# A change to a kernel

A Trainium2 kernel in raw Bass. Each change is traced through the code before it is run; then its result is given, and at the end why.

## The inputs

From the reference program:

~~~python
D_MODEL = 1024
BATCH = 1
SEQ = 512
DEPTH = 2
DEC_BATCH = 8
DEC_SEQ = 1
PAST_LEN = 4096
PAGE_SIZE = 128
N_BRANCH = 4
BR_WIDTH = D_MODEL // N_BRANCH
HEAD_DIM = 64
N_HEADS = BR_WIDTH // HEAD_DIM
RW_H = N_HEADS
RET_H = N_HEADS
GDN_H = N_HEADS
HG_H = N_HEADS
RW_LORA_W = D_MODEL // 16
RW_LORA_A = D_MODEL // 16
RW_LORA_G = D_MODEL // 8
RW_COLS = 3 * BR_WIDTH + RW_LORA_W + RW_LORA_A + RW_LORA_G
RW_GN_EPS = 64e-5
RET_COLS = 4 * BR_WIDTH
ROPE_BASE = 10000.0
GDN_CONV = 4
GDN_CONV_CH = 3 * BR_WIDTH
GDN_COLS = 4 * BR_WIDTH + 2 * GDN_H
HG_COLS = 4 * BR_WIDTH
GATE_COLS = N_BRANCH * D_MODEL
OFF_RET = RW_COLS
OFF_GDN = OFF_RET + RET_COLS
OFF_HG = OFF_GDN + GDN_COLS
OFF_GATE = OFF_HG + HG_COLS
IN_COLS = OFF_GATE + GATE_COLS
D_FF = ((8 * D_MODEL + 3 * 256 - 1) // (3 * 256)) * 256
CHUNK = 64
NORM_EPS = 1e-6
kernel_name = 'hybrid_rwkv7_retnet_gdn_hgrn2_step'
~~~

The reference program's inputs, by name, type and shape:

~~~text
x_prompt: float32 [1, 512, 1024]
x_sample: float32 [8, 1, 1024]
c_prompt: float32 [1, 1024]
c_sample: float32 [8, 1024]
state_rwkv: float32 [2, 8, 4, 64, 64]
state_rwkv_shift: float32 [2, 8, 1, 1024]
state_ret: float32 [2, 8, 4, 64, 64]
state_gdn: float32 [2, 8, 4, 64, 64]
state_gdn_conv: float32 [2, 8, 3, 768]
state_hgrn: float32 [2, 8, 4, 64, 64]
ada_w: float32 [2, 1024, 6144]
ada_b: float32 [2, 6144]
norm_mix_w: float32 [2, 1024]
w_in: float32 [2, 1024, 8200]
rw_mu: float32 [2, 1024]
rw_w0: float32 [2, 256]
rw_w2: float32 [2, 64, 256]
rw_a0: float32 [2, 256]
rw_a2: float32 [2, 64, 256]
rw_g2: float32 [2, 128, 256]
rw_k_k: float32 [2, 256]
rw_k_a: float32 [2, 256]
rw_r_k: float32 [2, 4, 64]
rw_ln_w: float32 [2, 256]
rw_ln_b: float32 [2, 256]
gdn_conv_w: float32 [2, 4, 768]
gdn_a_log: float32 [2, 4]
gdn_dt_bias: float32 [2, 4]
gdn_norm_w: float32 [2, 64]
hg_lb_logits: float32 [2, 256]
hg_norm_w: float32 [2, 256]
w_branch: float32 [2, 4, 256, 1024]
w_out: float32 [2, 1024, 1024]
norm_ffn_w: float32 [2, 1024]
w_gate_up: float32 [2, 1024, 5632]
w_down: float32 [2, 2816, 1024]
final_norm_w: float32 [1024]
~~~

## The kernel

This version passes the check below. Parts that the changes do not touch are left out, as marked.

~~~python
from contextlib import ExitStack
import numpy as np
import concourse.bass as bass
from concourse import mybir
F32 = mybir.dt.float32
F32R = mybir.dt.float32r
U8 = mybir.dt.uint8
ALU = mybir.AluOpType
ACT = mybir.ActivationFunctionType
AX_X = mybir.AxisListType.X
P128 = 128
D = 1024
KT = D // P128
SEQ, DEC = 512, 8
TT = SEQ + DEC
HALF = TT // 2
DEPTH = 2
HD = 64
CH = 128
BLK = 32
SBLK = BLK // 2
NC = SEQ // CH
D_FF = 2816
FT = D_FF // P128
# ... lines 25 to 30 stand in the diff
NEXP = -float(np.exp(-0.5))
def columns(*named):
    at, out = 0, {}
    for name, n in named:
        out[name] = (at, n)
        at += n
    return out, at
PARAMS, NPARAM = columns(
# ... lines 39 to 41 left out
CONSTS, NCONST = columns(
    ("ident", 128), ("ones", 128), ("blocks", 128), ("rot", 128), ("row0", 128), ("row64", 128), ("incl", 128),
# ... lines 44 to 46 left out
N_RET = 4 * CH + 2 * CH + 2 * CH
N_ADA = 6 * KT
N_ADA_FIRST = 2 * KT
# ... lines 50 to 52 left out
FILL, FILL_SHORT, FILL_CHUNK = 30, 0, 8
PARTS = (("lo", "hi"), ("hi", "lo"), ("hi", "hi"))
PARTS_BESIDE = {HG: 4, RW: 2, GD: 0, RT: 2}
DIAGONAL = 5
# ... lines 57 to 63 stand in the diff
STAGES = {n: len(x) for n, x in IDLE.items()}
def plan_layer():
    def gates(n):
        return [("gate", n, m) for m in range(KT)]
# ... lines 68 to 78 left out
    beside = {HG: project(RW), RW: gates(HG) + project(GD), GD: gates(RW) + project(RT), RT: gates(GD)}
    beside = {n: with_modulation(n, tasks) for n, tasks in beside.items()}
    plan = project(HG)
# ... lines 82 to 110 left out
def build(nc, xt, wall, wbranch, wsmall, params, lora, cond, consts, masks, rope, rettab, logits, fnorm, shift,
# ... lines 112 to 114 left out
    with ctx:
        def sb(name, shape, dt=F32):
            return ctx.enter_context(nc.sbuf_tensor(name, shape, dt))
# ... lines 118 to 122 left out
        def placed(name, at, shape, dt=F32):
# ... lines 124 to 136 left out
        H_hi = sb("H_hi", [P128, KT, TT], F32R)
        w_hi = sb("w_hi", [P128, 2, 8, P128], F32R)
        X = sb("X", [P128, KT, TT])
        MG = X
        Y = sb("Y", [P128, 2, TT])
        WB = sb("WB", [P128, 2, 2, 2, P128])
        wsm = placed("wsm", at_pj + n_h, [P128, 8, 64])
        wsm_hi, wsm_lo = (sb(n, [P128, 8, 64], F32R) for n in ("wsm_hi", "wsm_lo"))
# ... lines 145 to 151 stand in the diff
        CSK = CS[:, 0:KT * NMOD].rearrange("p (k n) -> p k n", k=KT)
        PICK = sb("PICK", [P128, NMOD])
        MOD = sb("MOD", [P128, N_ADA, NMOD])
        LB = sb("LB", [P128, DEPTH, 2])
        lb = sb("lb", [P128, 2])
        lbc = sb("lbc", [P128, 2])
        FN = sb("FN", [P128, KT])
        SHI = sb("SHI", [P128, 8, DEC])
        SHO = sb("SHO", [P128, 8, NMOD])
        CVI = sb("CVI", [P128, 6, 3, DEC])
        CVO = sb("CVO", [P128, 6, 3, NMOD])
        mark = sb("mark", [4, 1])
        HALVES = sb("HALVES", [P128, 2])
        NA = sb("NA", [4, 1])
        GC = sb("GC", [P128, 2, NC, 2])
        CD = sb("CD", [P128, 2, NC])
        EM = sb("EM", [P128, 2, NC])
        EC = sb("EC", [P128, 2, NC])
# ... lines 170 to 174 left out
        WK = arena[:, 0:at_tok].rearrange("p (w t i) -> p w t i", w=NSLOT, t=2)
        TK = arena[:, at_tok:at_scores].rearrange("p (w c t i) -> p w c t i", w=3, c=NC, t=2)
        SCF = arena[:, at_scores:at_scores + 4096]
# ... lines 178 to 182 left out
        SD = GRF[:, 0:1024].rearrange("p (b v) -> p b v", v=HD)
        RHS, U, ST = GRF[:, 1024:1280], GRF[:, 1280:1536], GRF[:, 1536:1792].rearrange("p (t i) -> p t i", t=2)
        TA = SCF[:, 0:1024].rearrange("p (b v) -> p b v", v=HD)
        TB = SCF[:, 1024:2048].rearrange("p (b v) -> p b v", v=HD)
        ROPE = WK[:, 5]
        RTB = WK[:, 7].rearrange("p t i -> p (t i)")[:, 0:N_RET]
        mx = ctx.enter_context(nc.psum_tensor("mx", [P128, 4, 512], F32))
        gm = ctx.enter_context(nc.psum_tensor("gm", [P128, 2, 2, 512], F32))
        quad = mx[:, :, 0:HALF]
        flat = mx.rearrange("p b x -> p (b x)")
        unit8 = mx[:, 0:2, :].rearrange("p e (x i) -> p (e x) i", x=4)
        unit8b = mx[:, 2:4, :].rearrange("p e (x i) -> p (e x) i", x=4)
        tok4 = [mx[:, 2 * j:2 * j + 2, :].rearrange("p t (c i) -> p t c i", c=NC) for j in range(2)]
        dec2 = [mx[:, 2 * j:2 * j + 2, :].rearrange("p k (b v) -> p (k b) v", v=HD) for j in range(2)]
# ... lines 197 to 202 stand in the diff
        def par(name, i=0, n=1):
            a = PARAMS[name][0]
            return PR[:, a + i:a + i + n]
        def half_of(lv):
            return slice(256 * (lv % 2), 256 * (lv % 2) + 256)
        def q4(x):
# ... lines 209 to 214 stand in the diff
            return x.unsqueeze(1).to_broadcast([P128, n, P128])
        def matrices(x):
            return x.rearrange("p t i -> p (t i)")[:, 0:1024].rearrange("p (u i) -> p u i", u=8)
        def halves(x, lv, late):
            return x.rearrange("p u (n h i) -> p u n h i", h=2, i=1 << lv)[:, :, :, late, :]
        def packed(x, lv):
            return x.rearrange("p u (n i) -> p u n i", i=1 << lv)
        def dec(x):
            return x[:, :, SEQ:TT]
        def di(i):
            return DI[:, i, :].rearrange("p (t b) -> p t b", t=2)
        def dib(i):
            return DI[:, i, :].unsqueeze(2).to_broadcast([P128, 16, HD])
        INV, INVT = (WK[:, 7].rearrange("p t i -> p (t i)")[:, a:a + 512].rearrange("p (u i) -> p u i", i=BLK)
                     for a in (0, 512))
        COLUMNS = {n: WK[:, w].rearrange("p t i -> p (t i)") for n, w in ((RW, 5), (GD, 4))}
        DECAY = WK[:, 2].rearrange("p t i -> p (t i)")[:, 0:512].rearrange("p (u i) -> p u i", i=BLK)
        ROWS, COLS = SCF[:, 0:1024], SCF[:, 1024:2048]
        AD = {n: [room[:, j, 0:N_COND] for j in range(2)] for n, room in
              ((HG, WK[:, 7]), (RW, PJ[:, 1, 0:2]), (GD, PJ[:, 0, 4:6]), (RT, WK[:, 4]))}
        i64b = cst("i64").unsqueeze(1).to_broadcast([P128, 16, HD])
        def pj(n, j):
            return PJ[:, n % 2, 2 * j:2 * j + 2, :]
        layer_sems = {}
        for name in ["weights_used", "wb_loaded0", "wb_loaded1", "gemm_done", "evac0", "evac1", "gate_used", "gate_ready",
# ... lines 240 to 246 stand in the diff
        weights_used, wb_loaded = s["weights_used"], [s["wb_loaded0"], s["wb_loaded1"]]
        gemm_done, evac = s["gemm_done"], [s["evac0"], s["evac1"]]
        gate_used, gate_ready = s["gate_used"], s["gate_ready"]
        mix_done_v, mix_done_a = s["mix_done_v"], s["mix_done_a"]
        operands_v, operands_a = s["operands_v"], s["operands_a"]
        for_scalar, for_vector = s["for_scalar"], s["for_vector"]
        vector_step, scalar_step = s["vector_step"], s["scalar_step"]
        small_loaded, state_free, state_loaded = s["small_loaded"], s["state_free"], s["state_loaded"]
# ... lines 255 to 260 stand in the diff
        nums = sorted(x.num for x in s.values())
        assert nums == list(range(nums[0], nums[0] + len(nums)))
        init_loaded, init_step, init_act, final_add, final_act, final_sq, final_sum, final_rs, final_y, y_stored = (
            ctx.enter_context(nc.semaphore(n)) for n in
# ... lines 265 to 271 left out
        MKF = SCF[:, 0:(LEVELS + 1) * P128].rearrange("p (l i) -> p l i", l=LEVELS + 1)
        with nc.Block() as blk:
            @blk.sync
            def _(sp):
                for dst, src in ((X[:, :, :], xt), (CN[:, :], consts), (MKF, masks), (CI, cond),
# ... lines 277 to 280 left out
            def _(dve):
                count = Count()
                def step(ins):
# ... lines 284 to 290 stand in the diff
                for l in range(DEPTH):
                    step(dve.tensor_tensor(LE[:, l, :], LG[:, l, :], top, ALU.subtract))
                dve.wait_ge(init_act, 2)
# ... lines 294 to 298 left out
                step(dve.tensor_reduce(WK[:, 3, 0, 0:8].rearrange("p (h q) -> p q h", h=2),
                                       cst("ident").rearrange("p (q h x) -> p q h x", h=2, x=SBLK), AX_X, ALU.add))
                step(dve.tensor_reduce(HALVES[:, :], WK[:, 3, 0, 0:8].rearrange("p (h q) -> p h q", h=2), AX_X, ALU.add))
                for l in range(1, DEPTH):
                    step(dve.tensor_tensor(LE[:, l, :], LE[:, l, :], total, ALU.mult))
                    step(dve.tensor_tensor(LB[:, l, :], LB[:, l - 1, :], LE[:, l, :], ALU.add))
                step(dve.memset(CS[:, :], 0.0))
                step(dve.tensor_tensor(CSK, CI, CG, ALU.mult))
                step(dve.tensor_reduce(PICK[:, :], cst("ident").rearrange("p (c n) -> p n c", c=4)[:, 0:NMOD, :], AX_X, ALU.add))
            @blk.scalar
            def _(act):
                act.wait_ge(init_loaded, 96)
                act.activation(CG, CI, ACT.Sigmoid).then_inc(init_act, 1)
                act.wait_ge(init_step, 2 * DEPTH + 1)
                act.activation(LE, LE, ACT.Exp).then_inc(init_act, 1)
        nc.all_engine_barrier()
        with nc.Fori(0, DEPTH) as layer:
# ... lines 316 to 351 left out
            consumer, at = [-1] * N_ADA_FIRST, []
# ... lines 353 to 372 left out
            def _(sp):
# ... lines 374 to 389 left out
                for kind, n, m in plan:
                    if kind == "proj" and (n, m) == (HG, 4):
                        sp.dma_start(xsave, X[:, :, :]).then_inc(x_saved, 16)
# ... lines 393 to 404 left out
                while i < N_WALL:
                    load_tile(i)
                    i += 1
# ... lines 408 to 413 stand in the diff
                pool.tensor_tensor(wsm_lo[:, :, :], wsm[:, :, :], wsm_hi[:, :, :].bitcast(F32), ALU.subtract
                                   ).then_inc(beta_split, 1)
                scalar_made = 0
                for j, (i, _) in enumerate(splits):
                    for jx in range(max(0, j - 2), j):
                        if jx in pool_sums and (jx == j - 2 or i - RING < len(consumer) and consumer[i - RING] > at[jx]):
# ... lines 420 to 424 left out
                    if j in on_scalar:
                        scalar_made += 1
                        pool.wait_ge(hi_made, scalar_made)
                    else:
                        pool.tensor_tensor(hi, ring[:, i % RING], zero, ALU.add).then_inc(pool_step, 1)
                        pool.wait_ge(pool_step, j + 1 - scalar_made)
                    pool.tensor_tensor(ring_lo[:, i % RING], ring[:, i % RING], hi.bitcast(F32), ALU.subtract
                                       ).then_inc(parts_ready, 1)
            @blk.tensor
            def _(pe):
                count = Count()
                used = [0, 0]
                def operands(most=FILL, sem=operands_v):
                    fill(most)
                    pe.wait_ge(sem, count.next(sem))
# ... lines 440 to 450 left out
                def split_tile():
                    i = used[0]
                    used[0] += 1
                    pe.wait_ge(parts_ready, count.next(parts_ready))
# ... lines 455 to 470 left out
                def beta():
                    pe.wait_ge(beta_split, 2)
# ... lines 473 to 543 left out
                def feature_sums():
# ... lines 545 to 547 left out
                    ins.then_inc(mix_done_a, 1)
# ... lines 549 to 554 left out
                def head_sums(src):
                    return over_pair(lambda t: cst("blocks"), lambda t: src[:, t, :])
                def to_tokens(j, src):
                    for t in range(2):
                        for c in range(NC):
                            ins = pe.transpose(mx[:, 2 * j + t, CH * c:CH * (c + 1)], src[:, t, CH * c:CH * (c + 1)],
                                               cst("ident"))
                    return ins
                def scores(j, cp, kk, qq):
                    for t in range(2):
                        for ci in range(2):
                            for e in range(2):
                                c = slice(CH * (2 * cp + ci), CH * (2 * cp + ci + 1))
                                r = slice(HD * e, HD * (e + 1))
                                x = CH * (2 * t + ci)
# ... lines 570 to 575 stand in the diff
                            for b in range(CH // BLK):
                                for e in range(2):
                                    s = slice(CH * c + BLK * b, CH * c + BLK * (b + 1))
                                    r = slice(HD * e, HD * (e + 1))
                                    x = 1280 + BLK * ((2 * e + t) * NC + c)
                                    ins = pe.matmul(flat[BLK * b:BLK * (b + 1), x:x + BLK], kk[r, t, s], qq[r, t, s],
                                                    start=True, stop=True)
                    return ins
                def inverse(cp):
                    def blocks():
                        for u in range(8):
                            for a in (0, 2 * BLK):
                                yield u, u // 2 * NC + 2 * cp + u % 2, slice(a, a + BLK), slice(a + BLK, a + 2 * BLK)
                    operands(FILL_SHORT)
                    for u, m, i, j in blocks():
                        ins = pe.matmul(mx[j, 0, BLK * u:BLK * (u + 1)], LT[i, u, j], INV[i, m, :], start=True, stop=True)
                    ins.then_inc(mix_done_a, 1)
                    operands(FILL_SHORT, operands_a)
                    for u, m, i, j in blocks():
                        ins = pe.matmul(mx[i, 1, BLK * u:BLK * (u + 1)], PRODUCT[j, u, 0:BLK], INVT[j, m, :],
                                        start=True, stop=True)
                        if i.start == 0:
                            ins = pe.matmul(mx[j, 2, BLK * u:BLK * (u + 1)], INVT[j, m, :], PRODUCT[j, u, 0:BLK],
                                            start=True, stop=True)
                    ins.then_inc(mix_done_v, 1)
                    yield
                    top, low = slice(0, 2 * BLK), slice(2 * BLK, 4 * BLK)
                    operands(FILL_SHORT)
                    for u in range(8):
                        ins = pe.matmul(mx[low, 3, HD * u:HD * (u + 1)], LT[top, u, low], TOP[top, u, :], start=True, stop=True)
                    ins.then_inc(mix_done_a, 1)
                    operands(FILL_SHORT, operands_a)
                    for u in range(8):
                        ins = pe.matmul(mx[top, 0, HD * u:HD * (u + 1)], PRODUCT[low, u, :], MT[low, u, low],
                                        start=True, stop=True)
                    ins.then_inc(mix_done_v, 1)
                    yield
                def chunk(n, c, qin, ain):
                    cs = slice(CH * c, CH * (c + 1))
                    heads = [(t, e, (e * 2 + t) * 2 + c % 2, HD * (2 * t + e)) for t in range(2) for e in range(2)]
# ... lines 616 to 621 stand in the diff
                            ins = pe.matmul(mx[:, 0, f:f + HD], ain[:, t, cs], state[:, t, HD * e:HD * (e + 1)],
                                            start=True, stop=n == GD)
                            if n == RW:
                                ins = pe.matmul(mx[:, 0, f:f + HD], AK[:, u, :], Vh[:, f:f + HD],
                                                start=False, stop=True)
                        ins.then_inc(mix_done_v, 1)
                        operands(FILL_CHUNK)
                        for t, e, u, f in heads:
                            ins = pe.matmul(mx[:, 1, f:f + HD], MT[:, u, :], RHS[:, f:f + HD], start=True, stop=True)
                        ins.then_inc(mix_done_v, 1)
                        operands(FILL_CHUNK)
                    if c % 2:
                        pe.wait_ge(operands_a, count.next(operands_a))
                    for t in range(2):
                        o = mx[:, 3, P128 * t:P128 * (t + 1)]
                        if n != GD:
                            ins = pe.matmul(o, K[:, t, :], V[:, t, :], start=True, stop=n != RW)
                        if n in (RW, GD):
                            ins = pe.matmul(o, B[:, t, :], U[:, P128 * t:P128 * (t + 1)], start=n == GD, stop=True)
                    ins.then_inc(mix_done_v, 1)
                    for t in range(2):
                        for tt, e, u, f in heads:
                            if tt != t:
# ... lines 645 to 651 stand in the diff
                                          skip_group_check=True)
                        ins = pe.matmul(mx[:, 2, P128 * t:P128 * (t + 1)], state[:, t, :], qin[:, t, cs], start=False,
                                        stop=True, skip_group_check=True)
                    ins.then_inc(mix_done_a, 1)
                    if c % 2:
                        operands(FILL_SHORT, operands_a)
                def samples(n):
                    operands()
                    for j in ([0, 1] if n in (RW, GD) else [1]):
                        for k in range(2):
                            x = (TA, TB)[j][:, 8 * k:8 * k + 8, :].rearrange("p b v -> p (b v)")
                            ins = pe.matmul(mx[:, 2 * j + k, :], cst("blocks"), x, start=True, stop=True)
                    ins.then_inc(mix_done_v, 1)
                    yield
                    operands()
                    for k in range(2):
                        x = TA[:, 8 * k:8 * k + 8, :].rearrange("p b v -> p (b v)")
                        ins = pe.matmul(mx[:, k, :], cst("blocks"), x, start=True, stop=True)
                    ins.then_inc(mix_done_v, 1)
                    yield
                def rms_out():
                    operands()
                    head_sums(WK[:, 1]).then_inc(mix_done_a, 1)
                    yield
                    yield
                def hgrn():
                    yield
                    yield
                    yield
                    yield
                    operands()
# ... lines 683 to 699 stand in the diff
                    yield
                    yield
                    yield
                    for k, t in ((0, 6), (1, 6), (2, 7)):
                        operands(FILL, operands_a)
                        over_pair(lambda tt: LO[:, k, P128 * tt:P128 * (tt + 1)],
                                  lambda tt: PJ[:, 1, t, :]).then_inc(mix_done_a, 1)
                    yield
                    operands()
                    head_sums(WK[:, 4]).then_inc(mix_done_a, 1)
                    yield
                    operands()
                    head_sums(WK[:, 4]).then_inc(mix_done_v, 1)
                    yield
                    yield
                    operands()
                    to_tokens(0, pj(RW, 2))
                    to_tokens(1, pj(RW, 1)).then_inc(mix_done_v, 1)
                    operands()
                    to_tokens(0, WK[:, 1]).then_inc(mix_done_v, 1)
                    diagonal_scores(WK[:, 1], WK[:, 0]).then_inc(mix_done_v, 1)
# ... lines 721 to 723 left out
                    for cp in range(2):
                        operands()
                        scores(0, cp, pj(RW, 1), WK[:, 6])
                        scores(1, cp, WK[:, 1], WK[:, 6]).then_inc(mix_done_v, 1)
# ... lines 728 to 730 left out
                        scores(1, cp, WK[:, 1], WK[:, 0]).then_inc(mix_done_v, 1)
# ... lines 732 to 738 left out
                    head_sums(WK[:, 3]).then_inc(mix_done_v, 1)
                    yield
                    operands()
                    head_sums(WK[:, 0]).then_inc(mix_done_a, 1)
                    yield
                    yield
                def gdn():
                    for _ in range(6):
                        yield
                    for _ in range(2):
                        operands()
                        head_sums(WK[:, 0]).then_inc(mix_done_a, 1)
                        yield
                    operands()
                    over_pair(lambda t: CN[0:4, CONSTS["sel"][0] + P128 * t:CONSTS["sel"][0] + P128 * (t + 1)],
                              lambda t: AB[0:4, :]).then_inc(mix_done_v, 1)
                    operands()
                    over_pair(lambda t: CN[32:36, CONSTS["sel"][0] + P128 * t:CONSTS["sel"][0] + P128 * (t + 1)],
                              lambda t: AB[32:36, :]).then_inc(mix_done_v, 1)
# ... lines 758 to 761 left out
                    to_tokens(1, WK[:, 4]).then_inc(mix_done_v, 1)
# ... lines 763 to 769 left out
                    ins.then_inc(mix_done_v, 1)
# ... lines 771 to 776 left out
                    diagonal_scores(pj(GD, 1), WK[:, 1]).then_inc(mix_done_v, 1)
# ... lines 778 to 780 left out
                    for cp in range(2):
# ... lines 782 to 786 left out
                        ins.then_inc(mix_done_v, 1)
# ... lines 788 to 790 left out
                        scores(1, cp, pj(GD, 1), WK[:, 1]).then_inc(mix_done_v, 1)
# ... lines 792 to 798 left out
                def retention():
                    for j in range(2):
                        operands()
                        over_pair(lambda t: cst("rot"), lambda t: pj(RT, j)[:, t, :]).then_inc(mix_done_v, 1)
# ... lines 803 to 805 left out
                    to_tokens(1, WK[:, 3]).then_inc(mix_done_v, 1)
                    yield
                    for cp in range(2):
                        operands()
                        scores(0, cp, pj(RT, 1), pj(RT, 0)).then_inc(mix_done_v, 1)
# ... lines 811 to 858 left out
            def _(act):
                count = Count()
                g = [0]
                def step(ins, sem=scalar_step):
                    ins.then_inc(sem, 1)
                    act.wait_ge(sem, count.next(sem))
                def from_vector():
                    act.wait_ge(for_scalar, count.next(for_scalar))
                def products():
                    act.wait_ge(mix_done_a, count.next(mix_done_a))
                def rsqrt(out, src, scale, eps, sem=for_vector):
                    step(act.activation(out, src, ACT.Ln, scale=scale, bias=cst(eps)))
                    step(act.activation(out, out, ACT.Exp, scale=-0.5), sem)
# ... lines 872 to 877 left out
                def take_modulation(n, m):
                    src, done = large_done(N_COND)
                    act.activation(AD[n][m // ADA_STEP % 2], src[:, 0, :], ACT.Copy).then_inc(done, 1)
# ... lines 881 to 890 left out
                def round_weights():
# ... lines 892 to 895 left out
                    if j < len(splits):
                        wait_for_tile(act, j)
                        act.activation(w_hi[:, j % 2], ring[:, splits[j][0] % RING], ACT.Copy).then_inc(hi_made, 1)
# ... lines 899 to 915 left out
                def take_chunk(c, out):
                    products()
                    step(act.activation(out[:, :, CH * c:CH * (c + 1)],
                                        mx[:, 2, 0:256].rearrange("p (t i) -> p t i", t=2), ACT.Copy), operands_a)
                def inverse():
                    products()
                    for a, sem in ((BLK, scalar_step), (3 * BLK, operands_a)):
                        r = slice(a, a + BLK)
                        step(act.activation(PRODUCT[r, :, 0:BLK], mx[r, 0, 0:8 * BLK].rearrange("p (u i) -> p u i", u=8),
                                            ACT.Copy), sem)
# ... lines 926 to 939 left out
                def hgrn():
# ... lines 941 to 944 left out
                    step(act.activation(WK[:, 0], pj(HG, 0), ACT.Sigmoid))
                    step(act.activation(WK[:, 1], x, ACT.Abs))
                    step(act.activation(WK[:, 1], WK[:, 1], ACT.Exp, scale=-1.0))
                    step(act.activation(WK[:, 1], WK[:, 1], ACT.Ln, bias=cst("one")), for_vector)
                    yield
                    from_vector()
                    step(act.activation(WK[:, 1], WK[:, 2], ACT.Exp))
                    step(act.activation(WK[:, 3], WK[:, 3], ACT.Exp), for_vector)
                    yield
                    from_vector()
                    step(act.activation(WK[:, 1], WK[:, 1], ACT.Ln), for_vector)
                    yield
                    from_vector()
                    step(act.activation(di(0), dec(WK[:, 1]), ACT.Exp))
                    step(act.activation(WK[:, 2, :, 0:SEQ], WK[:, 0, :, 0:SEQ], ACT.Exp))
# ... lines 960 to 975 stand in the diff
                    act.wait_ge(rows_ready, 1)
                    act.dma_start(of_layer(shift_out).rearrange("l p k n -> (l p) k n"), SHO[:, :, :]
                                  ).then_inc(rows_stored, 16)
                    step(act.activation(MT, units(cst("zero").to_broadcast([P128, P128])), ACT.Copy))
# ... lines 980 to 982 left out
                    from_vector()
# ... lines 984 to 991 left out
                    step(act.activation(q4(WK[:, 2]), quad, ACT.Copy), for_vector)
# ... lines 993 to 1097 left out
                for x, (kind, n, m) in enumerate(plan):
# ... lines 1099 to 1104 left out
                    elif kind == "proj":
                        src, done = large_done()
                        act.activation(h2(PJ[:, n % 2, m, :]), src, ACT.Copy).then_inc(done, 1)
                    elif kind == "beta":
                        src, done = large_done()
                        act.activation(h2(AB[:, :]), src[0:64], ACT.Copy).then_inc(done, 1)
# ... lines 1111 to 1123 left out
                for k in range(0, KT, 2):
                    act.wait_ge(x_ready, k + 2)
                    act.dma_start(X[:, k:k + 2, :], xsave[:, k:k + 2, :]).then_inc(x_loaded[k // 2], 16)
# ... lines 1127 to 1155 left out
            def _(dve):
                count = Count()
                g = [0]
                tt, ts, stt = dve.tensor_tensor, dve.tensor_scalar, dve.scalar_tensor_tensor
                MUL, ADD, SUB = ALU.mult, ALU.add, ALU.subtract
                p = slice(0, SEQ)
                def step(ins, sem=vector_step):
                    ins.then_inc(sem, 1)
                    dve.wait_ge(sem, count.next(sem))
                def issue(ins, sem=vector_step):
                    ins.then_inc(sem, 1)
                    count.next(sem)
                def from_scalar():
                    dve.wait_ge(for_vector, count.next(for_vector))
                def products():
                    dve.wait_ge(mix_done_v, count.next(mix_done_v))
# ... lines 1172 to 1201 left out
                def cumulate(out, src):
                    for t in range(2):
                        for c in range(NC):
                            cs = slice(CH * c, CH * (c + 1))
# ... lines 1206 to 1211 left out
                def take_tokens(which, j, sem=vector_step):
                    step(dve.tensor_copy(TK[:, which].rearrange("p c t i -> p t c i"), tok4[j]), sem)
                def diagonal_inverse(n, blocks, sem):
# ... lines 1215 to 1227 left out
                    step(dve.transpose(ROWS, blocks.rearrange("p u i -> p i u").unsqueeze(2).to_broadcast(
                        [P128, BLK, 2, 4 * NC])), sem)
# ... lines 1230 to 1283 left out
                def chunk(n, c):
                    if n == RW:
                        for t in range(2):
                            step(ts((SM, SN)[c % 2][:, t, :], S[:, t, :], EM[:, t, c:c + 1], None, MUL),
                                 (vector_step, operands_v)[t])
                        now, then = S, S
                    else:
                        now, then = ((S, SM), (SM, S))[c % 2]
                    if n in (RW, GD):
                        products()
                        if n == RW:
                            step(ts(RHS, mx[:, 0, 0:256], -1.0, None, MUL), operands_v)
                        else:
                            step(tt(RHS, TK[:, 0, c].rearrange("p t i -> p (t i)"), mx[:, 0, 0:256], SUB), operands_v)
                        products()
                        step(dve.tensor_copy(U, mx[:, 1, 0:256]), operands_v)
                    products()
                    x = mx[:, 3, 0:256].rearrange("p (t i) -> p t i", t=2)
                    if n == RW:
                        for t in range(2):
                            (issue, step)[t](stt(ST[:, t, :], x[:, t, :], EC[:, t, c:c + 1], two_heads, MUL, MUL))
                    else:
                        step(tt(ST, x, two_heads.unsqueeze(1).to_broadcast([P128, 2, P128]), MUL))
                    sem = operands_v if c == 1 or (c == 0 and n != RW) or (c == 2 and n != RW) else vector_step
                    issue(stt(then[:, 0, :], now[:, 0, :], CD[:, 0, c:c + 1], ST[:, 0, :], MUL, ADD))
                    step(stt(then[:, 1, :], now[:, 1, :], CD[:, 1, c:c + 1], ST[:, 1, :], MUL, ADD),
                         sem)
# ... lines 1311 to 1329 left out
                def into_y(ins, last):
                    step(ins, branch_ready if last else vector_step)
                def free_y():
                    dve.wait_ge(gemm_done, g[0])
                def rms_out(n, out, weight):
                    step(tt(WK[:, 1], out, out, MUL), operands_v)
                    yield
                    from_scalar()
                    step(tt(out, out, WK[:, 1], MUL))
                    if n != HG:
                        step(tt(pj(n, 3), pj(n, 3), WK[:, 2], MUL))
                    free_y()
                    if weight is None:
                        into_y(tt(Y[:, :, :], out, pj(n, 3), MUL), True)
                    else:
# ... lines 1345 to 1364 stand in the diff
                    from_scalar()
                    step(tt(q, q, WK[:, 0], MUL))
                    step(stt(WK[:, 2], k, 0.0, WK[:, 1], ALU.min, SUB))
                    step(tt(WK[:, 3], WK[:, 2], k, SUB), for_scalar)
                    yield
                    from_scalar()
# ... lines 1371 to 1374 left out
                    step(ts(WK[:, 1], WK[:, 1], 1e-19, None, ALU.max), for_scalar)
                    yield
                    from_scalar()
# ... lines 1378 to 1380 left out
                    step(to_end(WK[:, 3], WK[:, 0]), for_scalar)
                    yield
                    for i, x in ((1, q), (2, k), (3, v)):
                        issue(dve.tensor_copy(di(i), dec(x)))
                    yield
                    from_scalar()
                    step(dve.tensor_copy(CD[:, :, :], chunked(WK[:, 2])[:, :, :, CH - 1]))
                    step(tt(WK[:, 2, :, p], WK[:, 2, :, p], q[:, :, p], MUL))
# ... lines 1389 to 1417 stand in the diff
                    P = PJ[:, 1]
                    r, k, v = pj(RW, 0), pj(RW, 1), pj(RW, 2)
                    projected(RW)
                    step(dve.tensor_copy(SHO[:, :, 0:1], P[:, :, SEQ - 1:SEQ]))
                    step(dve.tensor_copy(SHO[:, :, 1:], P[:, :, SEQ:TT]), rows_ready)
                    for j in range(4):
                        x, d = pj(RW, j), WK[:, 6]
                        step(tt(d[:, :, 1:SEQ], x[:, :, 0:SEQ - 1], x[:, :, 1:SEQ], SUB))
                        step(ts(d[:, :, 0:1], x[:, :, 0:1], -1.0, None, MUL))
                        step(tt(dec(d), SHI[:, 2 * j:2 * j + 2, :], dec(x), SUB))
                        for t in range(2):
                            step(stt(x[:, t, :], d[:, t, :], par("mu", 2 * j + t), x[:, t, :], MUL, ADD),
                                 for_scalar if (j, t) == (3, 1) else vector_step)
# ... lines 1431 to 1645 left out
                def add_square(k, sem=vector_step):
# ... lines 1647 to 1666 left out
                for kind, n, m in plan:
# ... lines 1668 to 1673 left out
                    else:
# ... lines 1675 to 1677 left out
                        if n == HG:
                            dve.wait_ge(x_saved, 16)
# ... lines 1680 to 1690 left out
                for m in range(KT):
                    dve.wait_ge(x_loaded[m // 2], 16)
# ... lines 1693 to 1700 left out
                def split_inner(f, sem):
                    from_scalar()
                    step(tt(AF_lo[:, f, :], AT[:, f % 2, :], AF_hi[:, f, :].bitcast(F32), SUB), sem)
# ... lines 1704 to 1716 left out
        with nc.Block() as blk:
# ... lines 1718 to 1739 left out
            def _(act):
# ... lines 1741 to 1745 left out
                act.activation(GT[:, :], GT[:, :], ACT.Exp, scale=-0.5).then_inc(final_rs, 1)
# ... lines 1747 to 1789 left out
    for lv in range(LEVELS):
# ... lines 1791 to 1806 left out
def kernel(**inputs):
# ... lines 1808 to 1842 left out
    def put(name, x):
        at, n = PARAMS[name]
# ... lines 1845 to 1888 left out
~~~

## The check

Each version is built for the chip and then run in the instruction-level simulator with its race detector on. The run must end, and the outputs must be finite and agree with the reference within bounds. A version can fail by a data race, a semaphore race, a deadlock, NaN or inf, wrong values, a read of memory that it has not written, or a refusal by the build. The simulator fills memory that was never written with NaN and refuses most reads of bytes that still belong to an earlier tile.

## Change 1, to the kernel above

~~~diff
--- before.py
+++ after.py
@@ -25,6 +25,8 @@
 NMOD = 1 + DEC
 RING = 4
 LEVELS = 7
+NEAR = 5
+ORDER = [0] + list(range(NEAR, 0, -1)) + [6, 7]
 NSLOT = 8
 HG, RW, GD, RT = range(4)
 PLACE = {RW: 0, RT: 1, GD: 2, HG: 3}
@@ -57,7 +59,7 @@
 BEFORE = {HG: [12, 8, 8, 8, 8], RW: [7, 11, 7, 12, 10, 10, 8, 8] + [5] * DIAGONAL,
           GD: [4, 4, 4, 4, 4, 6, 4, 4, 10, 8, 8, 4] + [5] * DIAGONAL,
           RT: [8, 4, 8]}
-PAIR = {HG: [4] * (LEVELS + 1) + [4, 4], RW: [3, 3, 3, 3, 4, 4],
+PAIR = {HG: [4] * 6, RW: [3, 3, 3, 3, 4, 4],
         GD: [4, 4, 3, 3, 4, 4], RT: [3, 3, 3]}
 AFTER = {HG: [8, 4, 4, 4], RW: [8, 4, 4, 4, 4], GD: [8, 4, 4, 4], RT: [8, 4, 4, 4]}
 IDLE = {n: BEFORE[n] + 2 * PAIR[n] + AFTER[n] for n in range(4)}
@@ -145,7 +147,7 @@
         AB = sb("AB", [64, TT])
         GT = sb("GT", [P128, TT])
         CN = sb("CN", [P128, NCONST])
-        MK = sb("MK", [P128, LEVELS + 1, P128], U8)
+        MK = sb("MK", [P128, NEAR + 1, BLK], U8)
         PR = sb("PR", [P128, NPARAM])
         LO = sb("LO", [P128, 3, 256])
         CS = sb("CS", [P128, (KT - 1) * NMOD + QUARTER])
@@ -197,6 +199,8 @@
         H_parts, MG_parts, AF_parts = ({"hi": a, "lo": b} for a, b in ((H_hi, H_lo), (MG_hi, MG_lo), (AF_hi, AF_lo)))
         RK, RB, AK, MT = (SC[:, k] for k in range(4))
         GAM = AK
+        RK16 = SCF[:, 0:2048].rearrange("p (u i) -> p u i", u=4 * NC)
+        DIAG = SCF[:, 2048:2560].rearrange("p (u i) -> p u i", i=BLK)
         def cst(name):
             a, n = CONSTS[name]
             return CN[:, a:a + n]
@@ -209,6 +213,8 @@
             return x.rearrange("p t (h i) -> p (t h) i", h=2)
         def h2(x):
             return x.rearrange("p (h i) -> p h i", h=2)
+        def level_decay(x):
+            return WK[:, (4, 1)[x % 2], :, 0:SEQ]
         def chunked(x):
             return x[:, :, 0:SEQ].rearrange("p t (c i) -> p t c i", c=NC)
         def units(x, n=8):
@@ -240,7 +246,7 @@
                      "mix_done_v", "mix_done_a", "operands_v", "operands_a", "for_scalar", "for_vector",
                      "vector_step", "scalar_step", "small_loaded", "state_free", "state_loaded", "store_ready",
                      "stored", "rope_loaded", "branch_ready", "x_ready", "rows_stored", "rows_ready",
-                     "hi_made", "pool_step", "parts_ready", "beta_split", "x_saved"] + [f"x_loaded{i}" for i in range(KT // 2)
+                     "hi_made", "pool_step", "scores_zeroed", "parts_ready", "beta_split", "x_saved"] + [f"x_loaded{i}" for i in range(KT // 2)
                      ] + [f"ring{i}" for i in range(RING)]:
             layer_sems[name] = ctx.enter_context(nc.semaphore(name))
         s = layer_sems
@@ -255,6 +261,7 @@
         store_ready, stored, rope_loaded = s["store_ready"], s["stored"], s["rope_loaded"]
         branch_ready, x_ready = s["branch_ready"], s["x_ready"]
         rows_ready, rows_stored = s["rows_ready"], s["rows_stored"]
+        scores_zeroed = s["scores_zeroed"]
         hi_made, pool_step, parts_ready, beta_split = s["hi_made"], s["pool_step"], s["parts_ready"], s["beta_split"]
         x_saved, x_loaded = s["x_saved"], [s[f"x_loaded{i}"] for i in range(KT // 2)]
         ring_full = [s[f"ring{i}"] for i in range(RING)]
@@ -284,7 +291,10 @@
                     ins.then_inc(init_step, 1)
                     dve.wait_ge(init_step, count.next(init_step))
                 dve.wait_ge(init_loaded, 96)
-                step(dve.tensor_copy(MK[:, :, :], MKF))
+                for b in range(0, CH, BLK):
+                    r = slice(b, b + BLK)
+                    step(dve.tensor_copy(MK[r, 1:, :], MKF[r, 0:NEAR, r]))
+                    step(dve.tensor_copy(MK[r, 0, :], MKF[r, LEVELS, r]))
                 step(dve.tensor_copy(top, LG[:, 0, :]))
                 for l in range(1, DEPTH):
                     step(dve.tensor_tensor(top, top, LG[:, l, :], ALU.max))
@@ -408,6 +418,7 @@
             @blk.gpsimd
             def _(pool):
                 zero = cst("zero").unsqueeze(2).to_broadcast([P128, 8, P128])
+                pool.memset(SCF[:, 0:2048], 0.0).then_inc(scores_zeroed, 1)
                 pool.wait_ge(small_loaded, 80)
                 pool.tensor_tensor(wsm_hi[:, :, :], wsm[:, :, :], zero[:, :, 0:64], ALU.add).then_inc(beta_split, 1)
                 pool.wait_ge(beta_split, 1)
@@ -570,6 +581,18 @@
                                 ins = pe.matmul(mx[:, 2 * j + e, x:x + CH], kk[r, t, c], qq[r, t, c],
                                                 start=True, stop=True)
                     return ins
+                def near_scores(at, kk, qq, b=0):
+                    size = b or BLK
+                    for t in range(2):
+                        for c in range(NC):
+                            for x in range(CH * c, CH * (c + 1), 2 * b or BLK):
+                                for e in range(2):
+                                    r = slice(HD * e, HD * (e + 1))
+                                    u = at + size * ((2 * e + t) * NC + c)
+                                    p = x % CH
+                                    ins = pe.matmul(flat[p:p + size, u:u + size], kk[r, t, x:x + size],
+                                                    qq[r, t, x + b:x + b + size], start=True, stop=True)
+                    return ins
                 def diagonal_scores(kk, qq):
                     for t in range(2):
                         for c in range(NC):
@@ -616,6 +639,7 @@
                     V, K, B = TK[:, 0, c], TK[:, 1, c], TK[:, 2, c]
                     Vh = V.rearrange("p t i -> p (t i)")
                     state = ((SM, SN) if n == RW else (S, SM))[c % 2]
+                    kept = RK16[:, 2 * (c // 2):] if n == HG else RK
                     operands(FILL_CHUNK)
                     if n in (RW, GD):
                         for t, e, u, f in heads:
@@ -645,7 +669,8 @@
                                 continue
                             o = mx[HD * e:HD * (e + 1), 2, P128 * t:P128 * (t + 1)]
                             if n != GD:
-                                pe.matmul(o, Vh[:, f:f + HD], RK[:, u, :], start=True, stop=False,
+                                row = (2 * e + t) * NC + c % 2 if n == HG else u
+                                pe.matmul(o, Vh[:, f:f + HD], kept[:, row, :], start=True, stop=False,
                                           skip_group_check=True)
                             if n in (RW, GD):
                                 pe.matmul(o, U[:, f:f + HD], RB[:, u, :], start=n == GD, stop=False,
@@ -683,17 +708,19 @@
                     to_tokens(0, pj(HG, 2))
                     to_tokens(1, WK[:, 3]).then_inc(mix_done_v, 1)
                     yield
-                    for cp in range(2):
-                        for lv in range(LEVELS + 1):
-                            operands()
-                            if lv == 0:
-                                scores(lv % 2, cp, pj(HG, 1), pj(HG, 0)).then_inc(mix_done_v, 1)
-                            else:
-                                scores(lv % 2, lv % 2, WK[:, 6], WK[:, 5]).then_inc(mix_done_v, 1)
-                            yield
-                        for ci in range(2):
-                            chunk(HG, 2 * cp + ci, WK[:, 2], None)
-                            yield
+                    for x, lv in enumerate(ORDER):
+                        operands()
+                        z = WK[:, 5 + x % 2]
+                        if lv == 0:
+                            near_scores(256, pj(HG, 1), pj(HG, 0)).then_inc(mix_done_v, 1)
+                        elif lv <= NEAR:
+                            near_scores((256, 1280)[x % 2], z, z).then_inc(mix_done_v, 1)
+                        else:
+                            near_scores({6: 256, 7: 1024}[lv], z, z, 1 << (lv - 1)).then_inc(mix_done_a, 1)
+                        yield
+                    for c in range(NC):
+                        chunk(HG, c, WK[:, 2], None)
+                        yield
                     yield from samples(HG)
                     yield from rms_out()
                 def rwkv():
@@ -960,16 +987,25 @@
                     step(act.activation(WK[:, 3, :, 0:SEQ], WK[:, 3, :, 0:SEQ], ACT.Exp), for_vector)
                     yield
                     yield
-                    for cp in range(2):
-                        for lv in range(LEVELS + 1):
-                            if lv < LEVELS:
-                                from_vector()
-                                x = WK[:, 4, :, half_of(lv + 1)]
-                                step(act.activation(x, x, ACT.Exp), for_vector)
-                            yield
-                        for ci in range(2):
-                            take_chunk(2 * cp + ci, WK[:, 3])
-                            yield
+                    for x in range(1, len(ORDER) + 1):
+                        if x < len(ORDER):
+                            from_vector()
+                            e = level_decay(x)
+                            step(act.activation(e, e, ACT.Exp), for_vector)
+                        else:
+                            products()
+                            for a in (0, 2 * BLK):
+                                src = flat[a:a + BLK, 256:768].rearrange("p (u i) -> p u i", i=BLK)
+                                step(act.activation(RK16[a:a + BLK, :, a + BLK:a + 2 * BLK], src, ACT.Copy))
+                            products()
+                            for e in range(2):
+                                src = mx[0:HD, 2 + e, :].rearrange("p (u i) -> p u i", i=HD)
+                                step(act.activation(RK16[0:HD, 8 * e:8 * e + 8, HD:CH], src, ACT.Copy),
+                                     (scalar_step, for_vector)[e])
+                        yield
+                    for c in range(NC):
+                        take_chunk(c, WK[:, 3])
+                        yield
                     yield from samples(HG)
                     yield from rms_out(HG)
                 def rwkv():
@@ -1345,20 +1381,25 @@
                         for t in range(2):
                             into_y(stt(Y[:, t, :], out[:, t, :], par(weight, t), pj(n, 3)[:, t, :], MUL, MUL), t == 1)
                     yield
-                def distances(cp, lv):
-                    b = 1 << (lv - 1)
-                    x = WK[:, 0, :, 256 * cp:256 * (cp + 1)].rearrange("p t (n i) -> p t n i", i=2 * b)
-                    o = WK[:, 4, :, half_of(lv)]
-                    step(tt(o.rearrange("p t (n i) -> p t n i", i=2 * b), x,
-                            x[:, :, :, b - 1:b].to_broadcast([P128, 2, 128 // b, 2 * b]), SUB))
-                    step(stt(o, o, -1.0, o, MUL, ALU.min), for_scalar)
-                def take_level(lv):
-                    products()
-                    x = unit8b if lv % 2 else unit8
-                    if lv == 0:
-                        step(tt(RK, x, units(cst("ident")), MUL))
-                    else:
-                        step(dve.copy_predicated(RK, units(MK[:, lv - 1, :]), x), operands_v if lv == LEVELS else vector_step)
+                def parts(x, b):
+                    x = x[:, :, 0:SEQ].rearrange("p t (n i) -> p t n i", i=2 * b)
+                    return x[:, :, :, 0:b], x[:, :, :, b:2 * b]
+                def distances(x):
+                    b = 1 << (ORDER[x] - 1)
+                    (early, late), (e, l) = parts(WK[:, 0], b), parts(level_decay(x), b)
+                    ref = early[:, :, :, b - 1:b].to_broadcast([P128, 2, SEQ // (2 * b), b])
+                    issue(tt(e, ref, early, SUB))
+                    step(tt(l, late, ref, SUB), for_scalar)
+                def decayed(x, q, k):
+                    b = 1 << (ORDER[x] - 1)
+                    (e, l), (early, late) = parts(level_decay(x), b), parts(WK[:, 5 + x % 2], b)
+                    issue(tt(early, parts(k, b)[0], e, MUL))
+                    step(tt(late, parts(q, b)[1], l, MUL), operands_v)
+                def take_level(x):
+                    products()
+                    at, lv = (256, 1280)[x % 2], ORDER[x]
+                    step(dve.copy_predicated(DIAG, MK[:, lv, :].unsqueeze(1).to_broadcast([P128, 4 * NC, BLK]),
+                                             flat[:, at:at + 512].rearrange("p (u i) -> p u i", i=BLK)))
                 def hgrn():
                     q, k, v = pj(HG, 0), pj(HG, 1), pj(HG, 2)
                     projected(HG)
@@ -1389,29 +1430,30 @@
                     step(tt(WK[:, 3, :, p], WK[:, 3, :, p], k[:, :, p], MUL), operands_v)
                     products()
                     take_tokens(0, 0)
-                    distances(0, 1)
+                    distances(1)
                     take_tokens(1, 1, operands_v)
                     yield
-                    for cp in range(2):
-                        cs = slice(256 * cp, 256 * (cp + 1))
-                        for lv in range(LEVELS + 1):
-                            if 0 < lv < LEVELS:
-                                distances(cp, lv + 1)
-                            if lv:
-                                from_scalar()
-                                h = half_of(lv)
-                                issue(tt(WK[:, 5, :, h], q[:, :, cs], WK[:, 4, :, h], MUL))
-                                step(tt(WK[:, 6, :, h], k[:, :, cs], WK[:, 4, :, h], MUL), operands_v)
-                            if lv:
-                                take_level(lv - 1)
-                            if lv == LEVELS:
-                                take_level(lv)
-                            if lv == LEVELS and cp == 0:
-                                distances(1, 1)
-                            yield
-                        for ci in range(2):
-                            chunk(HG, 2 * cp + ci)
-                            yield
+                    for x in range(len(ORDER)):
+                        if 0 < x < len(ORDER) - 1:
+                            distances(x + 1)
+                        if x:
+                            from_scalar()
+                            decayed(x, q, k)
+                            if ORDER[x - 1] <= NEAR:
+                                take_level(x - 1)
+                        else:
+                            dve.wait_ge(scores_zeroed, 1)
+                            step(dve.memset(DIAG, 0.0))
+                        if x == len(ORDER) - 1:
+                            for b in range(0, CH, BLK):
+                                r = slice(b, b + BLK)
+                                if b == CH - BLK:
+                                    from_scalar()
+                                step(dve.tensor_copy(RK16[r, :, r], DIAG[r]), operands_v if b == CH - BLK else vector_step)
+                        yield
+                    for c in range(NC):
+                        chunk(HG, c)
+                        yield
                     yield from samples(HG, WK[:, 3])
                     yield from rms_out(HG, WK[:, 3], "hg_norm")
                 def rwkv():
~~~

### Trace

1. The diff in order.
 - Constants: `NEAR = 5`, and `ORDER` = [0,5,4,3,2,1,6,7]. `PAIR[HG]` becomes six 4s.
 - `MK` shrinks to [128, 6, 32] U8. `RK16` = SCF 0:2048 and `DIAG` = SCF 2048:2560 are new. `level_decay` picks WK 4 or WK 1.
 - New semaphore `scores_zeroed`.
 - Init on VectorE: one `MK` copy becomes a loop of eight copies, all through `step`.
 - Pool memsets SCF 0:2048.
 - PE: `near_scores`, `kept`/`row` in `chunk`, and the `hgrn` loop over `ORDER`.
 - ScalarE: the `hgrn` loop copies levels 6 and 7 from PSUM into `RK16`.
 - VectorE: `parts`, `distances`, `decayed`, `take_level`, and the `hgrn` loop.

2. Slot counts. Does `IDLE[HG]` still match the yields? The middle part is 2 × 6 = 12. `ORDER` gives 8 yields and the chunks 4, so 12 on PE, ScalarE and VectorE alike. How hidden code shares tiles over these numbers is not printed.

3. `MK` contents. `MK[r, 1:, :]` takes `MKF[r, 0:NEAR, r]`, shape [32, 5, 32] on both sides, for levels 1 to 5. `MK[r, 0, :]` takes mask 7. The lines that build mask 7 are left out. A diagonal or inclusive-upper mask would both do, since levels 1 to 5 overwrite the strict upper part of each 32 block.

4. Init semaphore. The eight new copies raise `init_step`. Who else waits on it? `step` does `ins.then_inc(init_step, 1)`, and ScalarE has the unchanged line `act.wait_ge(init_step, 2 * DEPTH + 1)`, which is 5 for `DEPTH = 2`.
 Before the change: `MK` copy 1, `top` copy 2, `max` for l = 1 gives 3, and the two `subtract` steps into `LE[:, l, :]` give 4 and 5. The threshold of 5 fell exactly on the last `LE` write.
 After the change: b = 0 gives 1 and 2, b = 32 gives 3 and 4, b = 64 gives 5 and 6, b = 96 gives 7 and 8. Then `top` is 9, `max` is 10, and the `LE` subtracts are 11 and 12.
 ScalarE is therefore released at 5, after the first copy of b = 64, with seven steps still to come before `LE` is complete.

5. What ScalarE does then: `act.activation(LE, LE, ACT.Exp).then_inc(init_act, 1)`. It reads and writes all of `LE`. Does another wait cover it? Its only other wait is `init_loaded` at 96, for the input loads. The VectorE wait `dve.wait_ge(init_act, 2)` stands after the subtracts, so it orders nothing before them. The big-picture page of the Trainium skill says that engines run in parallel and are ordered only by semaphores. The `LE` writes at 11 and 12 are therefore unordered with the `Exp` on the same bytes. On the likely timing, `Exp` reads `LE` before anything has written it, so NaN can follow too.

6. PSUM placement in `near_scores`. Could row tiles e = 0 and e = 1 share a bank? With at = 256, e = 0 covers columns 256 to 511 (bank 0) and e = 1 covers 512 to 767 (bank 1). With at = 1280 the banks are 2 and 3. Level 7 uses 1024 + 64·idx, so e = 0 lies in bank 2 and e = 1 in bank 3. The PSUM page of the Trainium skill warns about different row tiles in one bank × quadrant; these addresses keep them apart.

7. Alternation of banks. At x = 1 VectorE signals `decayed(1)`, PE writes banks 2 and 3, and `take_level(0)` reads 0 and 1. At x = 4 PE writes 0 and 1 after `take_level(2)` is done. At x = 7 PE writes 2 and 3 after `take_level(5)` in slot 6. ScalarE reads level 6 in banks 0 and 1 meanwhile. No overlap.

8. Semaphore counts in `hgrn`. `for_scalar`: `distances(1)` to `distances(7)` give 7, and ScalarE waits 7 times. `for_vector`: 7 exponentials plus one final give 8, against 7 + 1 `from_scalar` calls. `mix_done_v`: x = 0 to 5 give 6 for six `take_level` calls. `mix_done_a`: 2 for 2. `operands_v`: tokens, seven `decayed` calls and the last `RK16` copy feed x = 0 to 7 and chunk 0; chunks 0, 1 and 2 feed 1, 2 and 3. All agree.

9. WAR on WK. `decayed(7)` writes WK 6, last read by PE at x = 5, and `take_level(5)` waited for that. `distances(x + 1)` reuses the decay buffer that `decayed(x - 1)` finished with.

10. `RK16` values. Index (2e + t)·4 + c matches `kept` offset 2·(c // 2) plus c % 2: for c = 3, e = t = 1 this gives 2 + 13 = 15. The Pool zeros reach VectorE through `scores_zeroed` and ScalarE through `distances(2)`. One doubt remains: `TB` lies over SCF 1024:2048, which chunk 3 now reads. The VectorE lines of `samples` are left out, so it stays undecided.

11. Weighing. The `hgrn` protocol holds on the printed lines. The init block does not: the threshold of 5 is met by mask copies on every schedule, before any layer runs, leaving `LE` accessed by ScalarE and VectorE with no order. The unordered access is certain; the unwritten read or NaN is its companion on the likely timing. The forecast is a data race on `LE`.

Verdict before the run: it fails with a data race (chance of passing: 4 in 100).

### Result

The version read memory that it had not written, or went out of bounds.

~~~text
RuntimeError: Attempt to read data for sbuf tensor arena_53 (id: 11) accessed memory that's uninitialized
~~~

## Trying a fix

Step 4 found this fault. `arena_53` likely holds `LE`, whose placement is left out; the `Exp` released at 5 reads it before writes 11 and 12 of `init_step`. The repair must count all eight `MK` copies: 8 + 2 * DEPTH = 12. Other printed waits need no change.

~~~diff
--- before.py
+++ after.py
@@ -320,5 +320,5 @@
                 act.wait_ge(init_loaded, 96)
                 act.activation(CG, CI, ACT.Sigmoid).then_inc(init_act, 1)
-                act.wait_ge(init_step, 2 * DEPTH + 1)
+                act.wait_ge(init_step, 2 * DEPTH + 8)
                 act.activation(LE, LE, ACT.Exp).then_inc(init_act, 1)
         nc.all_engine_barrier()
~~~

The `Exp` now starts only after both `subtract` writes into `LE`, and VectorE reaches 12 before it waits on `init_act`, so no deadlock arises. The risk is a second fault behind the first: the contents of mask 7, the hidden lines of `samples` that use `TB`, and slot sharing with hidden tasks are not printed. The printed `hgrn` counts and bank addresses agree, so a pass is more likely than not. Chance of passing: 86 in 100.

The patched version passed the check.

The run confirms the new threshold: with 12 counted, the unwritten read is gone and no second fault shows in the simulator; the patched version was not run on a chip. The patch moves only the start of `Exp`, whose input is `LE`, so the refused read in `arena_53` was that read of `LE`; the line that places `LE` there is still left out. The patch cures the fault and keeps the whole change, adding no order beyond the `LE` writes. Placing the mask copies directly behind the subtracts, with the threshold left at 5, is another place to mend.

## Why change 1 failed

A wait on a literal threshold names a number of increments, not an instruction, so every counted step put ahead of it moves the point it stands for. The rule comes from the code's own `step`. Only the exact count protected `LE` before.

A chip would be harmed, since nothing orders the two engines. An early `Exp` reads stale bytes, and the subtracts then overwrite its result. `dve.wait_ge(init_act, 2)` could already be met, so `LB` would be built without the exponential (not run).

The trace in hindsight. Steps 4 and 5 reached the cause, and their counts hold. The error is in step 11: it rightly called the unordered access "certain", but it ranked the unwritten read as "its companion on the likely timing", and so forecast a race.

What went unweighed is what follows from ScalarE being the early party. Its `Exp` is released with seven serialized VectorE steps still ahead, and in the printed init block the subtracts are the first writes to `LE`. Since the simulator refuses such a read, the access itself stops the run before the later subtract can form a racing pair with it. That followed from the printed `step` waits and the stated check.

The doubt in step 10 over `TB` concerns lines that the patched version leaves as they were, and that version passed in the simulator.

To carry over. When a change adds counted steps ahead of a wait on a literal threshold, recount which instruction now meets it. If the released engine reads a buffer whose first write is still to come, forecast an unwritten read before a race.
